# A change to a kernel

A Trainium2 kernel in raw Bass. Each change is traced through the code before it is run; then its result is given, and at the end why.

## The inputs

From the reference program:

~~~python
D_MODEL = 1024
BATCH = 1
SEQ = 128
DEPTH = 2
DEC_BATCH = 1
DEC_SEQ = 128
PAST_LEN = 128
GRID_W = 64
N_EVEN = (DEPTH + 1) // 2
N_ODD = DEPTH // 2
N_DIR = 2
HY_W = D_MODEL // 2
HY_ORDER = 2
HY_BANDS = 16
HY_EMB = 1 + 2 * HY_BANDS
HY_FF = 64
ML_W = D_MODEL // 2
ML_HEADS = 4
ML_HD = ML_W // ML_HEADS
ML_CHUNK = 64
EVEN_IN = 3 * HY_W + 4 * ML_W + N_DIR * 2 * ML_HEADS
ATT_HEADS = 16
ATT_HD = D_MODEL // ATT_HEADS
ATT_KV = 4
ATT_G = ATT_HEADS // ATT_KV
WINDOW = 128
QBLOCK = 128
ROPE_BASE = 10000.0
ODD_IN = (ATT_HEADS + 2 * ATT_KV) * ATT_HD
D_FF = 2816
N_EXPERTS = 8
TOP_K = 2
EPS = 1e-6
NEG = -1e30
kernel_name = "hyena_mlstm_swa_moe_diffusion_step"
~~~

The reference program's inputs, by name, type and shape:

~~~text
x_prompt: float32 [1, 128, 1024]
x_sample: float32 [1, 128, 1024]
state_C: float32 [1, 1, 2, 4, 128, 128]
state_n: float32 [1, 1, 2, 4, 128]
state_m: float32 [1, 1, 2, 4]
cache_k: float32 [1, 1, 4, 128, 64]
cache_v: float32 [1, 1, 4, 128, 64]
c: float32 [1, 1024]
c_ctx: float32 [1024]
norm1_g: float32 [2, 1024]
norm2_g: float32 [2, 1024]
w_ada: float32 [2, 1024, 6144]
b_ada: float32 [2, 6144]
ev_w_in: float32 [1, 1024, 3600]
ev_conv: float32 [1, 3, 1536]
hy_w1: float32 [1, 33, 64]
hy_b1: float32 [1, 64]
hy_w2: float32 [1, 64, 64]
hy_b2: float32 [1, 64]
hy_w3: float32 [1, 64, 2048]
hy_freq: float32 [1, 2, 64]
hy_d: float32 [1, 2, 512]
ml_b_gate: float32 [1, 2, 2, 4]
ml_norm_g: float32 [1, 4, 128]
ev_w_out: float32 [1, 1024, 1024]
ff_w1: float32 [1, 1024, 2816]
ff_w3: float32 [1, 1024, 2816]
ff_w2: float32 [1, 2816, 1024]
at_w_qkv: float32 [1, 1024, 1536]
at_q_g: float32 [1, 64]
at_k_g: float32 [1, 64]
at_sink: float32 [1, 16]
at_w_out: float32 [1, 1024, 1024]
moe_w_router: float32 [1, 1024, 8]
moe_b_router: float32 [1, 8]
moe_w1: float32 [1, 8, 1024, 2816]
moe_w3: float32 [1, 8, 1024, 2816]
moe_w2: float32 [1, 8, 2816, 1024]
~~~

## The kernel

This version passes the check below. Parts that the changes do not touch are left out, as marked.

~~~python
from contextlib import ExitStack
import concourse.bass as bass
import numpy as np
from concourse import mybir
ALU = mybir.AluOpType
ACT = mybir.ActivationFunctionType
F32 = mybir.dt.float32
F32R = mybir.dt.float32r
I32 = mybir.dt.int32
AX = mybir.AxisListType.X
P = 128
D = 1024
KD = D // P
G = 2
T = 128
# ... lines 16 to 19 left out
FF = 2816
NE = 8
QH, KV, AHD = 16, 4, 64
# ... lines 23 to 106 left out
def trunk(nc, a, o):
    with ExitStack() as ctx:
# ... lines 109 to 113 left out
        bank = [ctx.enter_context(nc.psum_tensor(f"bank{i}", [P, 512], F32)) for i in range(8)]
# ... lines 115 to 125 left out
        stage = sb("stage", [P, 512])
# ... lines 127 to 211 left out
        aqT = ar(5632, 2048).rearrange("p (j n) -> p j n", j=8)
        akT = [ar(c, 1024).rearrange("p (v n) -> p v n", v=KV) for c in (7680, 4096)]
        ckd = ar(8704, 512).rearrange("p (v d n) -> p v d n", v=KV, d=2)
        ckT = [ar(c, 512).rearrange("p (v n) -> p v n", v=KV) for c in (9216, 5120)]
        kd = ar(3072, 1024).rearrange("p (g v d n) -> p g v d n", g=G, v=KV, d=2)
# ... lines 217 to 249 left out
        dve = sem("dve_chain")
# ... lines 251 to 254 left out
        ada_stg = sem("ada_rows_staged")
        ada_col = sem("ada_columns_made")
# ... lines 257 to 270 left out
        rows_ok = sem("rows_ready")
# ... lines 272 to 275 left out
        tj_t = sem("projection_taken")
# ... lines 277 to 327 left out
        sc_mm = sem("logits_ready")
        sc_m = sem("logits_max")
        sc_e = sem("probs_ready")
# ... lines 331 to 334 left out
        pv_t = sem("values_taken")
# ... lines 336 to 406 left out
        for i, c0 in enumerate(PAIR_COLUMNS):
            for h, t in enumerate(halves(w_in, c0)):
# ... lines 409 to 413 left out
        OUT, FF, QKV, AOUT = [], [], [], []
        for t in halves(a["ev_w_out"][0], 0) + halves(a["ev_w_out"][0], 512):
            put(OUT, t)
# ... lines 417 to 424 left out
        for j, kind_chunk in enumerate(order(NCH)):
# ... lines 426 to 432 left out
        for j, t in enumerate([t for w in QKV_BLOCKS for t in halves(a["at_w_qkv"][0], 512 * w)]):
# ... lines 434 to 441 left out
        for t in halves(a["at_w_out"][0], 0) + halves(a["at_w_out"][0], 512):
            put(AOUT, t)
# ... lines 444 to 527 left out
        for f_ in (FFN0, experts_of(0)):
            for n_, (kind_, c_) in enumerate(order(f_[3])):
# ... lines 530 to 545 left out
        def _(sp):
# ... lines 547 to 565 left out
            for n, src in enumerate(stream):
# ... lines 567 to 578 left out
            def experts(r):
                f = experts_of(r)
                for n, (kind, t) in enumerate(order(f[3])):
# ... lines 582 to 584 left out
                    elif r == 0 and n < RAWX:
                        sp.wait_ge(used, sp_of(AOUT[0]) + 1)
# ... lines 587 to 602 left out
        def _(pool):
# ... lines 604 to 670 left out
            gp.dma_start(cv.rearrange("p (v n) -> p v n", v=KV), a["cache_v"][0, 0].rearrange("v s n -> s v n")
                         ).then_inc(ld_at, 16)
            gp.dma_start(qkg[:, 0:64], a["at_q_g"].to_broadcast([P, AHD])).then_inc(ld_at, 16)
            gp.dma_start(qkg[:, 64:128], a["at_k_g"].to_broadcast([P, AHD])).then_inc(ld_at, 16)
            gp.dma_start(sinkb, a["at_sink"].to_broadcast([P, QH])).then_inc(ld_at, 16)
            pool.wait_ge(x_l, inputs_split(3))
            for odd in range(2):
                other = slice(0, 64) if odd else slice(64, 128)
                gp.memset(akT[odd][other], 0.0).then_inc(az, 1)
                gp.memset(ckT[odd][other], 0.0).then_inc(az, 1)
            pool.wait_ge(gt_w, 32)
            spread_gates(2)
            pool.wait_ge(hr_mm, 4)
            spread_gates(3)
            n_pool = [0]
            def chained(ins):
                n_pool[0] += 1
                ins.then_inc(pool_c, 1)
                pool.wait_ge(pool_c, n_pool[0])
            pool.wait_ge(gb_l, 128)
            pool.wait_ge(r_ok, 1)
            pool.wait_ge(cb_t, 4 * (NE - 1))
            last_gate = rw[:, 68:88].rearrange("p (g e) -> p g e", g=G)[:, :, NE:NE + 1]
            for q in range(4):
                g, c = q // 2, slice(512 * (q % 2), 512 * (q % 2) + 512)
                chained(gp.tensor_tensor(stage[:], acc[:, g, c], Gb[:, g, c], ALU.mult))
                chained(gp.tensor_tensor(x[:, g, c], x[:, g, c], stage[:], ALU.add))
                chained(gp.tensor_scalar(acc[:, g, c], Gb[:, g, c], last_gate[:, g, :], None, ALU.mult))
                pool.sem_inc(x_sum, 1)
        @block.scalar
        def _(eng):
            sc = nc.scalar
            n_chain = [0]
            def link(ins):
                n_chain[0] += 1
                ins.then_inc(act, 1)
                eng.wait_ge(act, n_chain[0])
            eng.dma_start(crow[0:KD, :], a["c_ctx"].rearrange("(k p) -> k p", p=P)).then_inc(ld_c, 16)
            eng.dma_start(crow[KD:2 * KD, :], a["c"].rearrange("a (k p) -> (a k) p", p=P)).then_inc(ld_c, 16)
            eng.dma_start(cst[:, 0:NFIRST], a["constants"][:, 0:NFIRST]).then_inc(ld_k, 16)
            eng.dma_start(x[:, 0, :], a["x_prompt"][0]).then_inc(ld_x, 16)
            eng.dma_start(x[:, 1, :], a["x_sample"][0]).then_inc(ld_x, 16)
            eng.dma_start(arena[:, 1024:1024 + NCONST - NHELD], a["constants"][:, NHELD:NCONST]).then_inc(ld_f, 16)
            eng.wait_ge(ld_c, 32)
            sc.activation(crow, crow, ACT.Silu).then_inc(cond_r, 1)
            eng.wait_ge(cond_m, 1)
            turned_c = bank[3][:, 0:G * KD].rearrange("p (g k) -> p k g", g=G)
            eng.wait_ge(cond_s, 1)
            sc.copy(condz[:, :, 30:32], turned_c).then_inc(cond_s, 1)
            def high(n):
                high_of(eng, n)
            def stage_rows(p):
# ... lines 723 to 728 stand in the diff
            n_warm = [0]
            def warm(fn):
                n_warm[0] += 1
                sc.activation(warmed[:, n_warm[0]:n_warm[0] + 1], C("one"), fn)
            def norm_root(i):
                if i:
                    warm(ACT.Sqrt)
                if i == 0:
                    eng.wait_ge(ld_x, 32)
                    eng.wait_ge(ld_k, 16)
                def column(g, k):
                    return ssq[:, 6 * i + 3 * g + k:6 * i + 3 * g + k + 1]
                def half_squares(g, h):
                    c = slice(512 * h, 512 * h + 512)
                    if i == 2:
                        eng.wait_ge(resid, 2 * g + h + 1)
                    elif i:
                        eng.wait_ge(ro_t, 2 * (i - 1) + 2 * h + g + 1)
                    link(sc.activation(xn[:, g, c], x[:, g, c], ACT.Square, accum_out=column(g, h)))
                    if h == 0:
                        link(sc.activation(column(g, 2), column(g, 0), ACT.Identity, bias=C("eps"), scale=1.0 / D))
                def root(g):
                    sc.activation(rt[:, 2 * i + g:2 * i + g + 1], column(g, 1), ACT.Sqrt, bias=column(g, 2),
                                  scale=1.0 / D).then_inc(n_rt, 1)
                if i != 2:
                    half_squares(0, 0)
                    half_squares(1, 0)
                for g in range(G):
                    if i == 2:
                        half_squares(g, 0)
                    half_squares(g, 1)
                    root(g)
            def take_quarter(s, q):
                g, h = q // 2, q % 2
                eng.wait_ge(turned, 4 * s + q + 1)
                sc.copy(x_hi[:, 4 * h:4 * h + 4, T * g:T * g + T],
                        bank[4 + q][:, :].rearrange("p (j n) -> p j n", j=4)).then_inc(x_h, 1)
            def take_turned(s, norm):
                if norm is None:
                    for q in range(4):
                        take_quarter(s, q)
                    return
                l, part = norm % 2, 3 * (norm // 2)
                eng.wait_ge(modc_ok, (1, 2, 2, 3)[norm])
                n = 2 * MODULATED.index(s)
                for h in range(2):
                    eng.wait_ge(turned, 4 * s + h + 1)
                    for j in range(4):
                        k = 4 * h + j
                        ins = sc.activation(hF[:, k, 0:T], bank[4 + h][:, P * j:P * j + P], ACT.Identity,
                                            bias=modc[:, l, part, k, 0:1], scale=sca[:, norm, k, 0:1])
                    ins.then_inc(hT_a, 1)
                    if s < 5:
                        k4 = slice(4 * h, 4 * h + 4)
                        eng.wait_ge(hT_a, n + h + 1)
                        sc.copy(x_hi[:, k4, 0:T], hF[:, k4, 0:T]).then_inc(x_h, 1)
                        eng.wait_ge(hT_d, n + h + 1)
                        sc.copy(x_hi[:, k4, T:2 * T], hF[:, k4, T:2 * T]).then_inc(x_h, 1)
# ... lines 787 to 853 left out
            high(IN[0])
            high(IN[1])
            take_turned(0, 0)
# ... lines 857 to 860 left out
            high(IN[2])
            take_proj(1, two_heads(qT, 0))
            high(IN[3])
# ... lines 864 to 868 left out
            high(IN[4])
# ... lines 870 to 874 left out
            high(IN[5])
            take_proj(4, two_heads(kT, 1))
            high(IN[6])
# ... lines 878 to 884 left out
            high(IN[7])
            take_pair(5, block_of(vrow, 0))
            high(IN[8])
# ... lines 888 to 891 left out
            high(IN[9])
            take_pair(7, block_of(u, 0))
            high(IN[10])
            take_spectra(4)
            take_spectra(5)
            high(IN[11])
            weights(0)
            weights(1)
            take_pair(9, block_of(u, HW))
            high(IN[12])
            weights(2)
            weights(3)
            high(IN[13])
            take_pair(11, block_of(u, 2 * HW))
            high(IN[14])
            eng.wait_ge(wt_mm, 4)
            eng.wait_ge(den_r, 1)
            sc.copy(den_rows[:, 0:512], bank[5][:, :]).then_inc(den_s, 1)
            eng.wait_ge(den_r, 2)
            sc.copy(den_rows[:, 512:512 + P], bank[3][:, 320:320 + P]).then_inc(den_s, 1)
            take_pair(13, lambda g, b: sc.activation(sigo[:, g, :], b[:, :], ACT.Sigmoid))
            warm(ACT.Sqrt)
            def scale_heads(dst, src, scales):
                for h in range(NH):
                    c = slice(P * h, P * h + P)
                    ins = sc.activation(dst[:, c], src[:, c], ACT.Identity, scale=scales[:, h:h + 1])
                return ins
            def scale_part(ready, dst, b, scales):
                eng.wait_ge(nu_ok, ready)
                scale_heads(dst, bank[b], scales).then_inc(pt_a, 1)
            def head_squares(g):
                for h in range(NH):
                    ins = sc.activation(hyT0[:, g, P * h:P * h + P], xn[:, g, HW + P * h:HW + P * h + P], ACT.Square,
                                        accum_out=sml[:, 32 + 4 * g + h:33 + 4 * g + h])
                ins.then_inc(hs_q, 1)
            eng.wait_ge(rd_ok, 1)
            scale_part(1, xn[:, 0, HW:2 * HW], 4, sml[:, 72:76])
            scale_part(2, xn[:, 1, HW:2 * HW], 5, sml[:, 76:80])
            eng.wait_ge(cv_ok, 5)
            scale_part(2, hyT0[:, 0, :], 0, sml[:, 0:4])
            scale_part(3, hyT0[:, 2, :], 4, sml[:, 80:84])
            eng.wait_ge(cv_ok, 6)
            scale_part(4, hyT0[:, 1, :], 5, sml[:, 84:88])
            scale_part(4, hyT0[:, 3, :], 1, sml[:, 4:8])
            eng.wait_ge(pa_d, 2)
            head_squares(0)
            eng.wait_ge(pa_d, 4)
            head_squares(1)
            eng.wait_ge(hs_q, 2)
            sc.activation(sml[:, 40:48], sml[:, 32:40], ACT.Sqrt, bias=C("eps"), scale=1.0 / HD).then_inc(hs_r, 1)
# ... lines 942 to 948 stand in the diff
            eng.wait_ge(cs_ok, 3)
            sc.copy(new_n, bank[0][0:64, :]).then_inc(cs_t, 1)
            eng.wait_ge(cs_t, 3)
# ... lines 952 to 962 stand in the diff
            high(OUT[3])
            high(FF[0])
            high(FF[1])
            eng.wait_ge(cs_t, 3)
            eng.dma_start(o["C"][0, 0].rearrange("d h i j -> i (d h) j"),
                          cout.rearrange("p d (h j) -> p (d h) j", h=NH)).then_inc(stored_st, 16)
            norm_root(1)
            take_turned(2, 2)
            high(FF[2])
            for c in range(NCH):
                chunk(FFN0, c)
            high(QKV[0])
            hidden_high(FFN0, NCH - 1)
            high(QKV[1])
            eng.wait_ge(stored_st, STATE_STORES)
            norm_root(2)
            take_turned(3, 1)
            high(QKV[2])
            def take_qkv(w):
                def take(g, b):
                    n = 512 if w < 2 else 256
                    sc.activation(sqs[:, g, 512 * w:512 * w + n], b[:, 0:n], ACT.Square)
                    return sc.copy(qkv[:, g, 512 * w:512 * w + 512], b[:, :])
                return take
            def take_queries(w):
                for g in range(G):
                    eng.wait_ge(at_t, 3 + 2 * w + g + 1)
                    sc.copy(aqT[:, 4 * w:4 * w + 4, T * g:T * g + T],
                            bank[4 + 2 * g + w][:, :].rearrange("p (j n) -> p j n", j=4)).then_inc(at_ta, 1)
            stats = sml[:, 0:48].rearrange("p (g n) -> p g n", g=G)
            for b, w in enumerate(QKV_BLOCKS):
                if b < 2:
                    high(QKV[3 + 2 * b])
                take_pair(15 + 2 * b, take_qkv(w))
                if b == 0:
                    high(QKV[4])
                if b == 2:
                    take_queries(0)
                eng.wait_ge(q_sq, b + 1)
                c = stats[:, :, 8 * w:min(8 * w + 8, QH + KV)]
                sc.activation(c, c, ACT.Sqrt, bias=C("eps"), scale=1.0 / AHD).then_inc(q_rt, 1)
                if b == 0:
                    eng.wait_ge(tj_t, 17)
                    eng.dma_start(o["v"][0, 0].rearrange("v s n -> s v n"),
                                  qkv[:, 0, 1280:1536].rearrange("p (v n) -> p v n", v=KV)).then_inc(stored_kv, 16)
                if b == 1:
                    eng.wait_ge(q_ok, 1)
                    eng.dma_start(o["k"][0, 0].rearrange("v s n -> s v n"),
                                  qkv[:, 0, 1024:1280].rearrange("p (v n) -> p v n", v=KV)).then_inc(stored_kv, 16)
            high(AOUT[0])
            high(AOUT[1])
            stage_rows(2)
            take_queries(1)
            warm(ACT.Exp)
            for v in range(KV):
                b = 3 * (v % 2)
                eng.wait_ge(sc_m, v + 1)
                if v >= 2:
                    eng.wait_ge(pt_mm, 3 * (v - 1))
                for i in range(12):
                    part, h = i // 4, i % 4
                    at = 8 * v + 4 * (part > 0) + h
                    ins = sc.activation(Pb[v % 2][:, P * i:P * i + P], bank[b + part][:, P * h:P * h + P], ACT.Exp,
                                        bias=sml[:, 64 + at:65 + at], scale=AHD ** -0.5,
# ... lines 1027 to 1040 stand in the diff
                high(n)
            eng.wait_ge(stored_kv, 32)
            norm_root(3)
            take_turned(5, 3)
            high(MOE0 + 2)
            warm(ACT.Exp)
            for q in range(4):
                h, g = q // 2, q % 2
                eng.wait_ge(hr_mm, q + 1)
                sc.copy(xr_hi[:, g, 512 * h:512 * h + 512], bank[6 - 2 * h + g][:, :]).then_inc(hr_t, 1)
            eng.wait_ge(r_l, 1)
            sc.activation(rw[:, 16:32], rw[:, 16:32], ACT.Exp).then_inc(r_e, 1)
            warm(ACT.Silu)
            def gathered(n, j, both):
                eng.wait_ge(gj_h, 4 * n + j + 1)
                got = bank[gather_banks(j, both)[0]][:, :].rearrange("p (k s t) -> p k s t", k=2, s=2)
                for i in range(2):
                    x_, _, at = own_input(NCH * (2 * n + i))
                    ins = sc.copy(x_[:, 2 * j:2 * j + 2, at:at + T], got[:, :, i, :])
                ins.then_inc(gx_h, 1)
            def experts(r):
                f = experts_of(r)
                if r:
                    for n in range(SPL):
                        ffn_high(f, n)
                for j in range(4):
                    gathered(PAIRS * r, j, True)
                for t in range(NCHE):
                    e, c = t // NCH, t % NCH
                    chunk(f, t)
                    if c == 3:
                        eng.wait_ge(st_mm, NE * r + e + 1)
                        sc.copy(PselT[e % 2][:], bank[2][:, 0:G * T]).then_inc(st_t, 1)
                    if e % 2 and e < NE - 1 and 6 <= c < 10:
                        gathered(PAIRS * r + e // 2 + 1, c - 6, False)
                hidden_high(f, NCHE - 1)
                take_rows(f, NCHE - 1)
            def store(r):
                for i in range(2):
                    c = slice(512 * i, 512 * i + 512)
                    for g, name in enumerate(("y_prompt", "y_sample")):
                        eng.wait_ge(fin, 4 * r + 2 * i + g + 1)
                        eng.dma_start(o[name][0][:, c], x[:, g, c]).then_inc(stored, 16)
            experts(0)
            store(0)
            eng.wait_ge(r_ok, 1)
            crowded = eng.value_load(flag[0:1, 0:1], min_val=0, max_val=1)
            with eng.If(crowded > 0):
                experts(1)
                store(1)
        @block.vector
        def _(eng):
# ... lines 1093 to 1101 left out
            def low(n0, n1=None):
                for n in range(n0, n0 + 1 if n1 is None else n1):
                    low_of(eng, n)
# ... lines 1105 to 1144 left out
            def gather_gates(l):
                for i, section in enumerate((2, 5)):
                    ins = v_.tensor_copy(gate_cols[:, i], modc[:, l, section].rearrange("p k g -> p g k"))
                ins.then_inc(gt_c, 1)
            def norm_rows(i):
                for g in range(G):
# ... lines 1151 to 1153 left out
                    v_.tensor_scalar(xn[:, g, :], x[:, g, :], rstd[:, c], None, ALU.mult).then_inc(rows_ok, 1)
            def take_turned(s, norm):
                if norm is None:
                    for q in range(4):
                        g, h = q // 2, q % 2
                        part = slice(4 * h, 4 * h + 4), slice(T * g, T * g + T)
                        eng.wait_ge(x_h, inputs_split(s) - 3 + q)
                        v_.tensor_tensor(x_lo[:, part[0], part[1]], bank[4 + q][:, :].rearrange("p (j n) -> p j n", j=4),
                                         x_hi[:, part[0], part[1]].bitcast(F32), ALU.subtract).then_inc(x_l, 1)
                    return
                l, part = norm % 2, 3 * (norm // 2)
                for h in range(2):
                    eng.wait_ge(turned, 4 * s + 2 + h + 1)
                    if h == 0:
                        eng.wait_ge(modc_ok, (1, 2, 2, 3)[norm])
                    for j in range(4):
                        k = 4 * h + j
                        ins = v_.tensor_scalar(hF[:, k, T:2 * T], bank[6 + h][:, P * j:P * j + P],
                                               sca[:, norm, k, 1:2], modc[:, l, part, k, 1:2], ALU.mult, ALU.add)
                    ins.then_inc(hT_d, 1)
                    if s < 5:
                        k4 = slice(4 * h, 4 * h + 4)
                        for g in range(G):
                            c = slice(T * g, T * g + T)
                            eng.wait_ge(x_h, inputs_split(s) - 3 + 2 * h + g)
                            v_.tensor_tensor(x_lo[:, k4, c], hF[:, k4, c], x_hi[:, k4, c].bitcast(F32), ALU.subtract
                                             ).then_inc(x_l, 1)
                if s < 5:
                    eng.wait_ge(x_l, inputs_split(s))
            def add_projection(n0, s):
                out = OUT if s == 0 else AOUT
                ahead = (FF[0], FF[1]) if s == 0 else (MOE0, MOE0 + 1)
                low(out[3])
                if s:
                    low(ahead[0])
                eng.wait_ge(gb_l, 32 * (s + 1))
                for i in range(4):
# ... lines 1191 to 1194 left out
                    if i == 1:
                        if s == 0:
                            low(ahead[0])
                        low(ahead[1])
# ... lines 1199 to 1203 left out
            low(IN[0])
# ... lines 1205 to 1207 left out
            take_turned(0, 0)
            low(IN[1])
# ... lines 1210 to 1214 left out
            low(IN[2])
# ... lines 1216 to 1223 left out
            low(IN[3])
# ... lines 1225 to 1228 left out
            low(IN[4])
            eng.wait_ge(ld_h2, 16)
            normalised(0)
            low(IN[5])
# ... lines 1233 to 1249 left out
            low(IN[6])
            normalised(1)
            low(IN[7])
# ... lines 1253 to 1257 left out
            low(IN[8])
# ... lines 1259 to 1275 left out
            low(IN[9])
            low(IN[10])
            short_conv(0)
            short_conv(1)
            low(IN[11])
            weighted(0)
            weighted(1)
            low(IN[12])
# ... lines 1284 to 1286 left out
            low(IN[13])
# ... lines 1288 to 1313 left out
            low(IN[14])
# ... lines 1315 to 1328 left out
            def add_part(g, part, at):
                eng.wait_ge(pt_a, part)
# ... lines 1331 to 1355 left out
            for g in range(G):
# ... lines 1357 to 1359 left out
                if g == 0:
                    eng.wait_ge(iz_ok, 3)
                    ins.then_inc(rows_ok, 1)
# ... lines 1363 to 1365 left out
            eng.sem_inc(rows_ok, 1)
            low(OUT[0])
            take_turned(1, None)
            low(OUT[1])
# ... lines 1370 to 1376 left out
            low(OUT[2])
# ... lines 1378 to 1412 left out
            take_turned(2, 2)
            low(FF[2])
            for c in range(NCH):
                chunk(FFN0, c)
            low(QKV[0])
# ... lines 1418 to 1429 left out
            take_turned(3, 1)
            low(QKV[1])
            low(QKV[2])
            stats = sml[:, 0:48].rearrange("p (g n) -> p g n", g=G)
            for b, w in enumerate(QKV_BLOCKS):
                nh = 8 if w < 2 else KV
                c = slice(8 * w, 8 * w + nh)
                if b < 2:
                    low(QKV[3 + 2 * b])
                if b == 0:
                    low(QKV[4])
                eng.wait_ge(tj_t, 15 + 2 * b + 2)
                for g in range(G):
                    ins = v_.tensor_reduce(stats[:, g, c],
                                           sqs[:, g, 512 * w:512 * w + AHD * nh].rearrange("p (h n) -> p h n", n=AHD),
                                           AX, ALU.add)
                ins.then_inc(q_sq, 1)
                eng.wait_ge(q_rt, b + 1)
                if b == 0:
                    eng.wait_ge(ld_at, 16 * 6)
                link(v_.reciprocal(stats[:, :, c], stats[:, :, c]))
                for g in range(G):
                    qk = qkv[:, g, 512 * w:512 * w + AHD * nh].rearrange("p (h n) -> p h n", n=AHD)
                    link(v_.tensor_tensor(qk, qk, bc(stats[:, g, c], AHD), ALU.mult))
                    gain = qkg[:, 0:64] if w < 2 else qkg[:, 64:128]
                    link(v_.tensor_tensor(qk, qk, gain.unsqueeze(1).to_broadcast([P, nh, AHD]), ALU.mult))
                half = qkv[:, 1, 512 * w:512 * w + AHD * nh].rearrange("p (h a b n) -> p h a b n", a=2, b=2, n=16)
                a1, a2 = half[:, :, :, 0, :], half[:, :, :, 1, :]
                cos, sin = (C(n).rearrange("p (a n) -> p a n", a=2).unsqueeze(1).to_broadcast([P, nh, 2, 16])
                            for n in ("cos", "sin"))
                tt = [rtmp[:, i, 0:32 * nh].rearrange("p (h a n) -> p h a n", a=2, n=16) for i in range(4)]
                v_.tensor_tensor(tt[0], a1, cos, ALU.mult)
                v_.tensor_tensor(tt[1], a2, sin, ALU.mult)
                v_.tensor_tensor(tt[2], a1, sin, ALU.mult)
                link(v_.tensor_tensor(tt[3], a2, cos, ALU.mult))
                v_.tensor_tensor(a1, tt[0], tt[1], ALU.subtract)
                link(v_.tensor_tensor(a2, tt[2], tt[3], ALU.add))
                eng.sem_inc(q_ok, 1)
                if b == 0:
                    for d in range(2):
                        ins = v_.tensor_copy(kd[:, :, :, d, :],
                                             qkv[:, :, 1024:1280].rearrange("p g (v n) -> p g v n", v=KV))
                    ins.then_inc(k_dup, 1)
                if b == 1:
                    for q in range(3):
                        eng.wait_ge(at_t, q + 1)
                        for odd in range(2):
                            part = slice(64 * odd, 64 * odd + 64)
                            src = bank[(4, 5, 7)[q]][part, :].rearrange("p (v n) -> p v n", v=KV)
                            dst = akT[odd][part, :, T * q:T * q + T] if q < 2 else ckT[odd][part]
                            ins = v_.tensor_copy(dst, src)
                        ins.then_inc(at_td, 1)
            def late_columns():
                eng.wait_ge(ada_col, 3)
                link(mod_columns(2, 16, 24))
                mod_scales(1, 1).then_inc(modc_ok, 1)
# ... lines 1486 to 1492 stand in the diff
                                           bank[b + part][:, :].rearrange("p (h n) -> p h n", h=4), AX, ALU.max)
                link(ins)
                link(v_.tensor_tensor(mx[:, 4:8], mx[:, 4:8], mx[:, 8:12], ALU.max))
                s4 = sinkb[:, 4 * v:4 * v + 4].unsqueeze(1).to_broadcast([P, 2, 4])
                m8 = mx[:, 0:8].rearrange("p (g h) -> p g h", g=2)
                neg = sml[:, 64 + 8 * v:72 + 8 * v]
                link(v_.scalar_tensor_tensor(m8, m8, AHD ** -0.5, s4, ALU.mult, ALU.max))
                link(v_.tensor_scalar(neg, mx[:, 0:8], -1.0, None, ALU.mult))
                link(v_.tensor_tensor(sml[:, 176 + 8 * v:184 + 8 * v].rearrange("p (g h) -> p g h", g=2),
                                      neg.rearrange("p (g h) -> p g h", g=2), s4, ALU.add))
                eng.sem_inc(sc_m, 1)
            def values(v):
                b = 3 * (v % 2)
                eng.wait_ge(sc_e, v + 1)
                sums, sk = sml[:, 96 + 12 * v:108 + 12 * v], sml[:, 144 + 8 * v:152 + 8 * v]
# ... lines 1508 to 1513 stand in the diff
                                           bank[b][:, TW * g:TW * g + TW].rearrange("p (h n) -> p h n", h=4),
                                           bc(sk[:, 4 * g:4 * g + 4], AHD), ALU.mult)
                ins.then_inc(pv_t, 1)
            maxima(0)
            for v in range(KV):
                if v + 1 < KV:
                    maxima(v + 1)
# ... lines 1521 to 1532 stand in the diff
            low(MOE0 + 2)
            L, E = rw[:, 0:16].rearrange("p (g e) -> p g e", g=G), rw[:, 16:32].rearrange("p (g e) -> p g e", g=G)
            sel = rw[:, 32:48].rearrange("p (g e) -> p g e", g=G)
            rank = rw[:, 48:64].rearrange("p (g e) -> p g e", g=G)
            top, dsum = rw[:, 64:66], rw[:, 66:68]
            gates = rw[:, 68:88].rearrange("p (g e) -> p g e", g=G)
            place = rw[:, 88:108].rearrange("p (g e) -> p g e", g=G)
            cnt = rw[:, 108:110]
            cmp1 = rw[:, 128:256].rearrange("p (g i j) -> p g i j", g=G, i=NE)
            cmp2 = rw[:, 256:384].rearrange("p (g i j) -> p g i j", g=G, i=NE)
            eng.wait_ge(ld_r, 32)
            eng.wait_ge(r_mm, 1)
            for g in range(G):
                ins = v_.tensor_tensor(L[:, g, :], bank[3 * g][:, 0:NE], msm[:, 64:72], ALU.add)
            link(ins)
            link(v_.tensor_reduce(top, L, AX, ALU.max))
            v_.tensor_tensor(E, L, bc(top, NE), ALU.subtract).then_inc(r_l, 1)
            Li = L.unsqueeze(3).to_broadcast([P, G, NE, NE])
            Lj = L.unsqueeze(2).to_broadcast([P, G, NE, NE])
            lower = C("tri").rearrange("p (i j) -> p i j", i=NE).unsqueeze(1).to_broadcast([P, G, NE, NE])
            v_.tensor_tensor(cmp1, Lj, Li, ALU.is_gt)
            link(v_.tensor_tensor(cmp2, Lj, Li, ALU.is_equal))
            link(v_.tensor_tensor(cmp2, cmp2, lower, ALU.mult))
            link(v_.tensor_tensor(cmp1, cmp1, cmp2, ALU.add))
            link(v_.tensor_reduce(rank, cmp1, AX, ALU.add))
            link(v_.tensor_scalar(sel, rank, 1.5, None, ALU.is_lt))
            v_.memset(gates, 0.0)
            link(v_.memset(place, -1.0))
            eng.sem_inc(r_sel, 1)
            def rows_low(h):
                c = slice(512 * h, 512 * h + 512)
                for g in range(G):
                    eng.wait_ge(hr_t, 2 * h + g + 1)
                    v_.tensor_tensor(xr_lo[:, g, c], bank[6 - 2 * h + g][:, :], xr_hi[:, g, c].bitcast(F32),
                                     ALU.subtract).then_inc(hr_l, 1)
            def router_gates():
                eng.wait_ge(r_e, 1)
                link(v_.tensor_tensor(E, E, sel, ALU.mult))
                link(v_.tensor_reduce(dsum, E, AX, ALU.add))
                link(v_.reciprocal(dsum, dsum))
                link(v_.tensor_tensor(gates[:, :, 1:9], E, bc(dsum, NE), ALU.mult))
                link(v_.tensor_scalar(cnt[:, 1:2], cnt[:, 0:1], float(P) + 0.5, None, ALU.is_gt))
                link(v_.tensor_copy(flag[0:1, 0:1], cnt[0:1, 1:2]))
                eng.sem_inc(r_ok, 1)
            rows_low(0)
            eng.wait_ge(r_pos, 1)
            v_.tensor_reduce(cnt[:, 0:1], bank[1][:, 16:24], AX, ALU.max)
            link(v_.tensor_tensor(place[:, :, 1:9], bank[1][:, 0:16].rearrange("p (g e) -> p g e", g=G), sel, ALU.mult))
            link(v_.tensor_scalar(place[:, :, 1:9], place[:, :, 1:9], 1.0, None, ALU.subtract))
            def selector(r, e):
# ... lines 1583 to 1653 left out
        def _(eng):
            pe = nc.tensor
            def mm(out, lhsT, rhs, start, stop):
                return pe.matmul(out, lhsT, rhs, start=start, stop=stop)
# ... lines 1658 to 1691 left out
            def idle_products(b, n):
                for _i in range(n):
                    mm(bank[b][:, :], ident_r[:], ident_r[:].unsqueeze(1).to_broadcast([P, 4, P]), True, True)
            def turn_half(s, g):
                eng.wait_ge(rows_ok, 2 * s + g + 1)
# ... lines 1697 to 1768 left out
            idle_products(1, 5)
            ada_half(7)
            idle_products(1, 3)
            ada_cols(0)
            idle_products(1, 13)
            ada_half(8)
            idle_products(1, 5)
# ... lines 1776 to 1815 left out
            for i, r in enumerate((5, 9, 10, 11)):
# ... lines 1817 to 1945 left out
            out_proj(0, OUT)
# ... lines 1947 to 1990 left out
                        continue
                    for j in range(2):
                        gh, gl = (t[:, b, P * j:P * j + P] for t in (g_hi, g_lo))
                        first, last = c % NCH == 0 and j == 0, c % NCH == NCH - 1 and j == 1
                        outs = [(bank[4 + 2 * g + h][:, :], slice(512 * h, 512 * h + 512)) for h in range(2)]
                        for out, cc in outs:
                            mm(out, gh, hi[:, j, cc], first, False)
                            mm(out, gh, lo[:, j, cc], False, False)
                        for out, cc in outs:
                            ins = mm(out, gl, hi[:, j, cc], False, last)
                    if f is FFN0 and last and g == 0:
                        ins.then_inc(ff_g0, 1)
                ins.then_inc(used, 1)
            ada(16)
            ada_half(34)
            turn_rows(2)
            eng.wait_ge(ro_t, 4)
            ada_half(35)
            idle_products(0, 4)
            for c in range(NCH):
                wide(FFN0, c, 0)
                if c:
                    turn_hidden(FFN0, c - 1)
                wide(FFN0, c, 1)
                if c:
                    down(FFN0, c - 1)
            turn_hidden(FFN0, NCH - 1)
            down(FFN0, NCH - 1)
            ada(18)
            ada_half(38)
            ada_half(39)
            ada_half(40)
            turn_rows(3)
            ada_half(41)
            ada_half(42)
            for b in range(3):
                in_pair(15 + 2 * b, 2 * b)
                if b == 1:
                    eng.wait_ge(k_dup, 1)
                    eng.wait_ge(ld_at, 16 * 6)
                    for q in range(3):
                        for v in range(KV):
                            src = (kd[:, q, v] if q < 2 else ckd[:, v]).rearrange("p d n -> p (d n)")
                            ins = pe.transpose(bank[(4, 5, 7)[q]][:, P * v:P * v + P], src, ident)
                        ins.then_inc(at_t, 1)
            def turn_queries(w):
                eng.wait_ge(q_ok, w + 2)
                for g in range(G):
                    for j in range(4):
# ... lines 2040 to 2056 stand in the diff
            idle_products(6, 3)
            eng.wait_ge(at_td, 3)
            turn_queries(0)
            eng.wait_ge(az, 4)
            eng.wait_ge(at_ta, 2)
            eng.wait_ge(tj_t, 21)
            scores(0)
            ada(23)
# ... lines 2065 to 2073 stand in the diff
                    idle_products(6, 5)
                if v == 3:
                    idle_products(7, 6)
                eng.wait_ge(sc_e, v + 1)
                for q in range(3):
                    n = 3 * v + q
                    if n == 1:
                        eng.wait_ge(modc_ok, 3)
                    if n >= 2:
                        eng.wait_ge(pt_t, n - 1)
                    for j in range(4):
                        i = 4 * q + j
                        ins = pe.transpose(bank[6 + n % 2][:, P * j:P * j + P], Pb[v % 2][:, P * i:P * i + P], ident)
                    ins.then_inc(pt_mm, 1)
# ... lines 2088 to 2094 stand in the diff
                    PT = [PTb[v % 2][:, P * (4 * q + h):P * (4 * q + h) + P] for q in range(3)]
                    mm(bank[b][:, AHD * h:AHD * h + AHD], PT[0], qkv[:, 0, own], True, True)
                    out = bank[b][:, TW + AHD * h:TW + AHD * h + AHD]
# ... lines 2098 to 2103 stand in the diff
            idle_products(7, 14)
            turn_rows(5)
            eng.wait_ge(ro_t, 8)
            eng.wait_ge(ld_r, 32)
            idle_products(2, 4)
            for h in range(2):
                eng.wait_ge(hT_a, 7 + h)
                eng.wait_ge(hT_d, 7 + h)
                for g in range(G):
                    for k in range(4 * h, 4 * h + 4):
                        ins = mm(bank[3 * g][:, 0:NE], hF[:, k, T * g:T * g + T], msm[:, NE * k:NE * k + NE],
                                 k == 0, k == KD - 1)
            ins.then_inc(r_mm, 1)
            for q in range(4):
                h, g = q // 2, q % 2
                for j in range(4):
                    k = 4 * h + j
                    ins = pe.transpose(bank[6 - 2 * h + g][:, P * j:P * j + P], hF[:, k, T * g:T * g + T], ident)
                ins.then_inc(hr_mm, 1)
            eng.wait_ge(r_sel, 1)
            sel = rw[:, 32:48].rearrange("p (g e) -> p g e", g=G)
            mm(bank[1][:, 0:8], C("prefix"), sel[:, 0, :], True, True)
            mm(bank[1][:, 8:16], C("prefix"), sel[:, 1, :], True, False)
            mm(bank[1][:, 8:16], ones[:, :], sel[:, 0, :], False, True)
            mm(bank[1][:, 16:24], ones[:, :], sel[:, 0, :], True, False)
            mm(bank[1][:, 16:24], ones[:, :], sel[:, 1, :], False, True).then_inc(r_pos, 1)
            idle_products(0, 3)
            def gather(n, j, both):
                eng.wait_ge(p_ok, n + 1)
                for rows, b, done in zip((xr_hi, xr_lo), gather_banks(j, both), (gj_h, gj_l)):
                    for kk in range(2):
                        k = 2 * j + kk
                        for g in range(G):
                            ins = mm(bank[b][:, 2 * T * kk:2 * T * kk + 2 * T], rows[:, g, P * k:P * k + P],
                                     Psel[:, g, :], g == 0, g == 1)
                    ins.then_inc(done, 1)
            def combine(n, e, h):
                if h == 0:
                    eng.wait_ge(st_t, n + 1)
                    eng.wait_ge(y_a, 2 * n + 2)
                    eng.wait_ge(y_d, 2 * n + 2)
                else:
                    eng.wait_ge(cb_t, 4 * n + 2)
                for i in range(2):
                    sel_, c = PselT[e % 2][:, T * h:T * h + T], slice(512 * i, 512 * i + 512)
                    mm(bank[2 + i][:, :], sel_, y_hi[:, c], True, False)
                    mm(bank[2 + i][:, :], sel_, y_lo[:, c], False, True).then_inc(cb, 1)
            def combine_last(n):
                eng.wait_ge(st_t, n + 1)
                for i in range(2):
# ... lines 2154 to 2215 left out
_OUTS = [("y_prompt", (1, T, D)), ("y_sample", (1, T, D)), ("C", (1, 1, NDIR, NH, HD, HD)), ("n", (1, 1, NDIR, NH, HD)),
         ("m", (1, 1, NDIR, NH)), ("k", (1, 1, KV, T, AHD)), ("v", (1, 1, KV, T, AHD))]
# ... lines 2218 to 2221 left out
    arrays, ins, outs = {}, {}, {}
# ... lines 2223 to 2225 left out
        ins[name] = nc.dram_tensor(f"in_{name}", arr.shape, mybir.dt.from_np(arr.dtype), kind="ExternalInput").ap()
# ... lines 2227 to 2231 left out
~~~

## The check

Each version is built for the chip and then run in the instruction-level simulator with its race detector on. The run must end, and the outputs must be finite and agree with the reference within bounds. A version can fail by a data race, a semaphore race, a deadlock, NaN or inf, wrong values, a read of memory that it has not written, or a refusal by the build. The simulator fills memory that was never written with NaN and refuses most reads of bytes that still belong to an earlier tile.

## Change 1, to the kernel above

~~~diff
--- before.py
+++ after.py
@@ -723,6 +723,8 @@
                 eng.wait_ge(ada_used, 2 * PHASES[p][1])
                 if p:
                     eng.wait_ge(ada_col, p)
+                if p == 1:
+                    eng.wait_ge(rows_ok, 3)
                 if p == 2:
                     eng.wait_ge(gt_w, 16)
                 sc.copy(stage[:], bank[PHASE_BANKS[p]][:, :]).then_inc(ada_stg, 1)
@@ -942,7 +944,6 @@
             eng.wait_ge(hs_i, 1)
             for g in range(G):
                 scale_heads(xn[:, g, HW:2 * HW], xn[:, g, HW:2 * HW], sml[:, 48 + 4 * g:52 + 4 * g]).then_inc(hs_s, 1)
-            high(OUT[0])
             for d in range(NDIR):
                 eng.wait_ge(cs_ok, d + 1)
                 sc.copy(cout[:, d, :], bank[4 + d][:, :]).then_inc(cs_t, 1)
@@ -952,11 +953,9 @@
             for d in range(NDIR):
                 eng.dma_start(o["n"][0, 0, d].rearrange("(a h) n -> a (h n)", a=1), new_n[32 * d:32 * d + 1, :]
                               ).then_inc(stored_n, 16)
-            take_quarter(1, 0)
-            take_quarter(1, 1)
+            high(OUT[0])
             stage_rows(1)
-            take_quarter(1, 2)
-            take_quarter(1, 3)
+            take_turned(1, None)
             high(OUT[1])
             gate_rows_out(0)
             high(OUT[2])
@@ -1027,14 +1026,13 @@
                                         accum_out=sml[:, 96 + 12 * v + i:97 + 12 * v + i])
                 sc.activation(sml[:, 144 + 8 * v:152 + 8 * v], sml[:, 176 + 8 * v:184 + 8 * v], ACT.Exp
                               ).then_inc(sc_e, 1)
-                if v == 1:
-                    high(AOUT[2])
                 for q in range(3):
                     n = 3 * v + q
                     eng.wait_ge(pt_mm, n + 1)
                     if v >= 2 and q == 0:
                         eng.wait_ge(pv_mm, v - 1)
                     sc.copy(PTb[v % 2][:, 512 * q:512 * q + 512], bank[6 + n % 2][:, :]).then_inc(pt_t, 1)
+            high(AOUT[2])
             gate_rows_out(1)
             take_turned(4, None)
             for n in (AOUT[3], MOE0, MOE0 + 1):
@@ -1486,7 +1484,7 @@
                 gather_gates(1)
             def maxima(v):
                 b = 3 * (v % 2)
-                eng.wait_ge(sc_mm, v + 1)
+                eng.wait_ge(sc_mm, 3 * v + 3)
                 mx = sml[:, 208:220]
                 for part in range(3):
                     ins = v_.tensor_reduce(mx[:, 4 * part:4 * part + 4],
@@ -1508,6 +1506,8 @@
                 link(v_.tensor_tensor(sk, sk, sums[:, 0:8], ALU.add))
                 link(v_.tensor_tensor(sk[:, 4:8], sk[:, 4:8], sums[:, 8:12], ALU.add))
                 link(v_.reciprocal(sk, sk))
+                if v < 2:
+                    low(AOUT[v])
                 eng.wait_ge(pv_mm, v + 1)
                 for g in range(G):
                     ins = v_.tensor_tensor(xn[:, g, TW * v:TW * v + TW].rearrange("p (h n) -> p h n", h=4),
@@ -1521,12 +1521,11 @@
                 if v == 0:
                     late_columns()
                 values(v)
-                if v < 3:
-                    low(AOUT[v])
             eng.wait_ge(pv_t, KV)
             for g in range(G):
                 eng.sem_inc(rows_ok, 1)
             take_turned(4, None)
+            low(AOUT[2])
             add_projection(4, 2)
             norm_rows(3)
             take_turned(5, 3)
@@ -2040,17 +2039,20 @@
                         c = 512 * w + P * j
                         ins = pe.transpose(bank[4 + 2 * g + w][:, P * j:P * j + P], qkv[:, g, c:c + P], ident)
                     ins.then_inc(at_t, 1)
+            def score_part(v, part):
+                b, g = 3 * (v % 2), min(part, 1)
+                if v >= 2:
+                    eng.wait_ge(sc_e, v - 1)
+                    if part == 0:
+                        eng.wait_ge(pv_t, v - 1)
+                for i in range(4):
+                    h = 4 * v + i
+                    keys = ckT[h % 2][:, v, :] if part == 1 else akT[h % 2][:, v, T * g:T * g + T]
+                    ins = mm(bank[b + part][:, P * i:P * i + P], aqT[:, h // 2, T * g:T * g + T], keys, True, True)
+                ins.then_inc(sc_mm, 1)
             def scores(v):
-                b = 3 * (v % 2)
-                if v >= 2:
-                    eng.wait_ge(pv_t, v - 1)
-                    eng.wait_ge(sc_e, v - 1)
-                for part, g in enumerate((0, 1, 1)):
-                    for i in range(4):
-                        h = 4 * v + i
-                        keys = ckT[h % 2][:, v, :] if part == 1 else akT[h % 2][:, v, T * g:T * g + T]
-                        ins = mm(bank[b + part][:, P * i:P * i + P], aqT[:, h // 2, T * g:T * g + T], keys, True, True)
-                ins.then_inc(sc_mm, 1)
+                for part in (1, 2, 0):
+                    score_part(v, part)
             ada_half(43)
             ada_half(44)
             ada_half(45)
@@ -2065,9 +2067,8 @@
             turn_queries(1)
             eng.wait_ge(at_ta, 4)
             eng.wait_ge(ada_stg, 3)
+            scores(1)
             for v in range(KV):
-                if v + 1 < KV:
-                    scores(v + 1)
                 b = 3 * (v % 2)
                 if v == 0:
                     ada_cols(2)
@@ -2088,7 +2089,10 @@
                 if v == 3:
                     eng.wait_ge(gt_c, 2)
                     pe.transpose(bank[2][0:32, 0:P], stage[:, 0:32], ident).then_inc(gt_m, 1)
-                idle_products(b + 1, 3)
+                if v + 2 < KV:
+                    score_part(v + 2, 1)
+                else:
+                    idle_products(b + 1, 3)
                 eng.wait_ge(pt_t, 3 * v + 3)
                 for h in range(4):
                     own = slice(1280 + AHD * v, 1280 + AHD * v + AHD)
@@ -2098,6 +2102,9 @@
                     mm(out, PT[1], cv[:, AHD * v:AHD * v + AHD], True, False)
                     ins = mm(out, PT[2], qkv[:, 1, own], False, True)
                 ins.then_inc(pv_mm, 1)
+                if v + 2 < KV:
+                    score_part(v + 2, 2)
+                    score_part(v + 2, 0)
             turn_rows(4)
             eng.wait_ge(pv_t, 4)
             out_proj(4, AOUT)
~~~

### Trace

1. Hunks in diff order.
 - `stage_rows`: for p == 1 adds `eng.wait_ge(rows_ok, 3)`; touches `stage`, `bank[PHASE_BANKS[1]]`, `ada_stg`.
 - ScalarE: `high(OUT[0])` moves from before the `cout` copies to after the `n` stores.
 - ScalarE: `stage_rows(1)` now precedes all four quarters of input 1 (banks 4 to 7, `x_hi`, `x_h`, `turned`).
 - ScalarE: `high(AOUT[2])` moves from v == 1 to after the head loop.
 - VectorE `maxima`: the wait becomes `sc_mm >= 3 * v + 3`.
 - VectorE `values`: `low(AOUT[v])` for v < 2 moves before the `pv_mm` wait; `low(AOUT[2])` moves after `take_turned(4, None)`.
 - TensorE: `scores` splits into `score_part` with one `sc_mm` increment each, parts in order 1, 2, 0; `scores(1)` goes before the loop; parts of v + 2 go inside trip v; `idle_products(b + 1, 3)` stays for v >= 2 only.

2. `stage_rows(1)`. Previously it followed `take_quarter(1, 0)` and `(1, 1)`, which wait `turned` at 5 and 6. Does losing those waits expose `stage`? `turn_half(1, 0)` waits `rows_ok, 2 * s + g + 1` = 3, so the old order carried rows_ok >= 3; the new line states it directly. TensorE reading `stage` for phase 0 is covered by `eng.wait_ge(ada_col, p)` with p = 1. The source bank is covered by `ada_used`. The VectorE increment to 3 rides on an instruction of g == 0, after earlier work in a strict FIFO; the g == 1 work was unordered with the copy before as well. TensorE's work between the `ada_cols` of phase 0 and `turn_half(1, 0)` is left out, so any other reader of `stage` there cannot be examined.

3. Can the new wait hang? The third `rows_ok` increment is on `ins`, issued ahead of `eng.wait_ge(iz_ok, 3)`; its line and the producer of `iz_ok` are left out. The ScalarE instructions ahead of the wait are those that stood ahead of `take_quarter(1, 0)`, which already needed rows_ok 3 through TensorE. `high(OUT[0])` was ahead of both. So rows_ok 3 gains no ScalarE prerequisite. `ada_used` is raised by TensorE in lines left out; it now must arrive without `x_h` from quarters 0 and 1. No printed line makes an ada product wait for `x_h`.

4. `high(OUT[0])` moved. Its consumer `low(OUT[0])` stands after `eng.sem_inc(rows_ok, 1)` on VectorE. ScalarE now first needs `cs_ok` 3. Would `cs_ok` need VectorE past `low(OUT[0])`? The increments are left out; the printed order only shows that ScalarE already met `cs_ok` 3 before its quarters. VectorE's own first wait after `low(OUT[0])` is on `x_h`, which follows on ScalarE either way. No cycle is visible.

5. `take_turned(1, None)` runs the same four `take_quarter` calls, q = 0..3, with `turned` 5 to 8. VectorE waits `inputs_split(1) - 3 + q`, and the increments keep that order. Between `stage_rows` and the quarters nothing shares a destination: one writes `stage`, the other `x_hi`.

6. `sc_mm` counts. Only TensorE raises it. scores(0): 1, 2, 3. scores(1): 4, 5, 6. Trip 0: part (2,1) = 7, (2,2) = 8, (2,0) = 9. Trip 1: 10, 11, 12. `maxima` waits 3, 6, 9, 12 for v = 0..3, each the full set of three banks. Matmuls complete in program order by the Trainium skill's TensorE page, so the last increment covers all parts whatever their order. Trips 2 and 3 add none.

7. PSUM reuse. For v = 2, b = 0. Part 1 writes bank 1 and part 2 bank 2 after `eng.wait_ge(sc_e, v - 1)` = 1: the Exp reads of head group 0 precede the attached increment, and the VectorE maxima precede Exp through `sc_m`. Are banks 1 and 2 used by the value products? `out` goes to `bank[b]` columns from 0 and from `TW`, and `values` reads `bank[b]` alone. So only part 0 meets them, and it waits `pv_t` 1. For v = 3, b = 3: banks 4 and 5 behind sc_e 2, bank 3 behind pv_t 2. Since `pv_t` rides on the last `tensor_tensor` of a FIFO engine, both g reads are over.

8. Banks 6 and 7 and the late columns. Trip 0 runs `ada_cols(2)`, whose bank is unprinted. VectorE reads it in `late_columns`, and TensorE waits `modc_ok, 3` at n == 1, before part (2,1). Hence that read is finished whichever of banks 1 or 2 it might be. At v == 3 `pe.transpose(bank[2][0:32, 0:P], ...)` follows `sc_e` 4, which follows Exp of group 2, so its bank 2 scores are spent.

9. `scores(1)` before the loop. It previously was the first thing in trip 0, after the same `at_ta, 4` and `ada_stg, 3`. Banks 3, 4, 5 are written; bank 5 held `turn_queries(1)` with w = 1, g = 0 (4 + 0 + 1), copied out by `take_queries(1)` before at_ta 4. Bank 4 held w = 0, g = 0, read before at_ta 2. Same protection.

10. Deadlock walk. VectorE: maxima(0) at 3, maxima(1) at 6, both before TensorE's loop needs it. `late_columns` waits ada_col 3 from trip 0. values(0) waits sc_e 1, runs `low(AOUT[0])`, then pv_mm 1. TensorE trip 0 needs sc_e 1, modc_ok 3 and pt_t up to 3, none of which waits on values(0); it raises pv_mm 1, then part (2,0) waits pv_t 1, which values(0) gives. VectorE trip 1: maxima(2) at 9 is then met; values(1) needs sc_e 2, from ScalarE after sc_m 2, already given. TensorE trip 1 raises pv_mm 2 and waits pv_t 2: met. maxima(3) at 12, then values(2). ScalarE v = 2 waits pt_mm 3 and sc_m 3; v = 3 waits pt_mm 6 and pv_mm 2. No loop closes.

11. `low(AOUT[0])` earlier. Could its ring wait need TensorE to pass pv_t 1? `high(AOUT[0])` and `high(AOUT[1])` are issued before the head loop. The wait inside `low_of` is left out. The old place was after values(0), where TensorE had no later weight product before `turn_rows(4)`: the loop only holds attention products and the transposes. So any `used` count it awaits is already reached by the projections. `sk` is settled by `link(v_.reciprocal(sk, sk))` before it.

12. AOUT[2]. ScalarE: high(AOUT[2]), gate rows, quarters of input 4, then AOUT[3]. VectorE: take_turned(4), low(AOUT[2]), then `low(out[3])` inside `add_projection`. Each chunk is split once, in rising order, and high precedes low. ScalarE's high was satisfiable at v == 1, so it is satisfiable later. The AOUT[2] product of `out_proj(4, AOUT)` comes after both; VectorE reaches the low without waiting on it.

13. Operands. `score_part` gives part 0: g = 0 with akT, part 1: g = 1 with ckT, part 2: g = 1 with akT. `min(part, 1)` reproduces (0, 1, 1). The last of the aqT, akT and ckT reads occur no later in TensorE's stream than before, so later overwriting of the arena meets no later reader. Values are unchanged, and every 128-column block is a closed start/stop group.

14. Weighing: the riskiest new access is part 1 of v + 2 writing bank b + 1 inside trip v; `eng.wait_ge(sc_e, v - 1)` closes it. The second risk, `stage_rows(1)` ahead of the quarters, rests on the rows_ok wait, with some TensorE lines unseen. No printed line leads to a fault; the forecast is a pass.

Verdict before the run: it passes the check (chance of passing: 83 in 100).

### Result

The version passed the check. It also gave the right result on a Trainium2 chip.

## Why change 1 passed

A near version failed with a data race:

~~~text
RaceCondition: Single-core race (core 0)
WRITE(stage) without proper synchronization with prior op READ(stage) which is DVE instruction #162, but this WRITE is only synchronized with DVE instructions through #161.
Prior Instruction I-5869 : DVE TensorTensor wait:S[projection_taken]>=15 out=[dt.float32@arena_set+11776:[[16896, 128], [1, 1024]]] in=[dt.float32@arena_set+11776:[[16896, 128], [1, 1024]], dt.float32@stage_set:[[512, 128], [0, 2], [1, 512]]] op=AluOpType.mult  update:S[dve_chain]++1
Current Instruction I-2362 : ACT TensorCopy wait:S[ada_columns_made]>=1 out=[dt.float32@stage_set:[[512, 128], [1, 512]]] in=[dt.float32@bank2_set:[[512, 128], [1, 512]]]  update:S[ada_rows_staged]++1
~~~

From that version to this one:

~~~diff
--- before.py
+++ after.py
@@ -724,4 +724,6 @@
                 if p:
                     eng.wait_ge(ada_col, p)
+                if p == 1:
+                    eng.wait_ge(rows_ok, 3)
                 if p == 2:
                     eng.wait_ge(gt_w, 16)
@@ -1520,9 +1522,9 @@
                     late_columns()
                 values(v)
-            low(AOUT[2])
             eng.wait_ge(pv_t, KV)
             for g in range(G):
                 eng.sem_inc(rows_ok, 1)
             take_turned(4, None)
+            low(AOUT[2])
             add_projection(4, 2)
             norm_rows(3)
~~~

The easiest place to break was `stage_rows(1)`, which writes `stage`. Before the change it ran after `take_quarter(1, 0)` and `take_quarter(1, 1)`. Those waited on `turned`, which TensorE could raise only after `turn_half(1, 0)` had met `rows_ok` 3. The old order thus carried the third VectorE increment to ScalarE.

The change puts `stage_rows(1)` first, so that protection goes. `eng.wait_ge(rows_ok, 3)` under `if p == 1:` restores it directly.

The near version has the new order without that wait. Its message names the write as I-2362, an ACT copy from `bank2` into `stage` whose printed wait is `ada_columns_made` 1; the `ada_used` wait of `stage_rows` stands ahead of it and does not cover the read either. The earlier read is I-5869, a DVE multiply that takes `stage` as an operand. ACT was synchronized with DVE through #161, and the read is #162. `ada_col` orders the copy after TensorE's column work and does not cover that later DVE read.

The multiply itself stands in left-out lines. Its place before the third `rows_ok` increment on VectorE's queue is not printed, but the clean run shows it: the added wait is the only difference ahead of the copy, since the other hunk moves `low(AOUT[2])` much later on VectorE. The rule, that a write to `stage` needs a wait covering the last reader on another engine, comes from the message.

The trace in hindsight. The forecast was right. Step 2 decided it: it found that moving the copy loses the `turned` waits, that these carried `rows_ok` 3 (2 * 1 + 0 + 1), and that the new line replaces them. It did not identify the VectorE read of `stage` shown in the message; it named only TensorE as a reader and left any other open. Step 14 ranked this second, behind the score banks.

Step 11's "only" is loose: the loop also holds `idle_products` and, in trip 0, `ada_cols(2)`, which does not change its conclusion. The recounts hold: `sc_mm` 3, 6, 9, 12; `turned` 5 to 8; `sc_e` 1 and 2 with `pv_t` 1 and 2 for the reused banks.

Steps 2, 3, 4, 8, 11 and 12 touched left-out lines: `ada_used`, `iz_ok`, `cs_ok`, the bank of `ada_cols(2)`, the body of `low_of`. The run settles those doubts for the simulator, and the chip run gave the right result.

To carry over. When a write to a shared staging buffer is moved ahead of other waits on its engine, list which engines' reads those waits covered indirectly, and check that a remaining or added wait still covers each reader.
